# A change to a kernel

A Trainium2 kernel in raw Bass. Each change is traced through the code before it is run; then its result is given, and at the end why.

## The inputs

From the reference program:

~~~python
D_MODEL = 1024
BATCH = 1
SEQ = 512
DEPTH = 1
CHUNK = 64
S5_WIDTH = 512
S5_GROUP = 16
S5_GROUPS = S5_WIDTH // S5_GROUP
S5_STATE = 64
DT_MIN = 1e-3
DT_MAX = 1e-1
MLA_HEADS = 8
QK_NOPE = 64
QK_ROPE = 32
V_HEAD = 64
Q_LORA = 384
KV_LORA = 256
ROPE_THETA = 10000.0
Q_BLOCK = 128
SGU_WIDTH = 512
SGU_GROUPS = 4
SGU_CHUNK = 128
N_BRANCH = 3
BRANCH_WIDTH = 512
FF_HIDDEN = -(-8 * D_MODEL // (3 * 256)) * 256
DEEPNORM_ALPHA = (2 * DEPTH) ** 0.25
DEEPNORM_BETA = (8 * DEPTH) ** -0.25
LN_EPS = 1e-5
RMS_EPS = 1e-6
NEG_INF = -1e30
IN_WIDTHS = (S5_WIDTH, Q_LORA, KV_LORA, QK_ROPE, SGU_WIDTH, SGU_WIDTH, N_BRANCH * D_MODEL)
IN_OFFSETS = tuple(int(o) for o in np.cumsum(IN_WIDTHS)[:-1])
IN_WIDTH = sum(IN_WIDTHS)
_first_inputs = first_inputs
_narrow_inputs = first_inputs
DEPTH_2 = 2
N_MIXERS = 2
N_ATTN_LAYERS = (DEPTH_2 + 1) // 2
N_MLSTM_LAYERS = DEPTH_2 // 2
DIL_CONFIGS = ((128, 1), (512, 4), (2048, 16))
N_GROUPS = len(DIL_CONFIGS)
ATTN_HEADS = 8
def setup_inputs(seed=0):
    out = dict(first_inputs(seed))
    for name, value in second_inputs(seed + 1).items():
        if name != "x":
            out[name + "_2"] = value
    return out
def setup_inputs(seed=0):
    import zlib
    import numpy as np
    out = dict(_drawn_inputs(seed))
    spreads = {}
    factors = {'s5_b_glu': 8.0,
     'attn_norm_2': 8.0,
     'attn_w_in_2': 8.0,
     'attn_w_out_2': 8.0,
     'mlstm_norm_2': 64.0,
     'mlstm_w_in_2': 64.0,
     'mlstm_conv_w_2': 200.0,
     'mlstm_conv_b_2': 200.0,
     'mlstm_ig_bias_2': 200.0,
     'mlstm_fg_bias_2': 200.0,
     'mlstm_head_gain_2': 200.0,
     'mlstm_w_out_2': 64.0,
     'ffn_norm_2': 8.0,
     'ffn_w_in_2': 8.0,
     'ffn_w_out_2': 8.0}
    for name, (base, spread) in spreads.items():
        noise = np.random.default_rng([zlib.crc32(name.encode()), seed]).standard_normal(out[name].shape)
        drawn = base * np.exp(spread * noise) if base else spread * noise
        out[name] = jnp.asarray(drawn.astype(out[name].dtype))
    for name, factor in factors.items():
        out[name] = (out[name] * factor).astype(out[name].dtype)
    return out
~~~

## The kernel

This version passes the check below. Parts that the changes do not touch are left out, as marked.

~~~python
from contextlib import ExitStack
import numpy as np
import concourse.bass as bass
from concourse import mybir
F32 = mybir.dt.float32
F32R = mybir.dt.float32r
I32 = mybir.dt.int32
ALU = mybir.AluOpType
ACT = mybir.ActivationFunctionType
AX = mybir.AxisListType
P = 128
SEQ = 512
TB = SEQ // P
D = 1024
KD = D // P
FF = 2816
FFH = FF // P // 2
# ... lines 18 to 28 left out
RUNS = [("w_proj", 8, 18), ("w_mla_v", 8, 1), ("w_mla_head", 5, 8), ("w_merge_a", 12, 16), ("w_glu", 8, 2),
        ("w_merge_b", 12, 8),
        ("w_mix_out", 8, 8),
        ("w_ff0_in_a", 8, 22), ("w_ff0_out_a", 11, 8), ("w_ff0_in_b", 8, 22), ("w_ff0_out_b", 11, 8),
        ("w_att", 0, 64), ("w_att_out", 8, 8),
# ... lines 34 to 41 left out
COLS = {}
_c = 0
for _name, _n in [("b_ada", 48), ("b_proj", 14), ("b_gate", 24), ("b_glu", 4), ("s5_d", 4), ("q_norm", 3),
# ... lines 45 to 47 left out
    COLS[_name] = _c
    _c += _n
N_COLS = _c
SWAP16 = [(i + 16) % 32 for i in range(32)]
RES = {"mix": 0, "ff0": 1, "att": 3, "ff1": 4, "ml": 6, "ff2": 7}
SQ = {"ln0": 0, "ln1": 1, "att": 2, "ff1": 3, "ml": 4, "ff2": 5, "final": 6}
H_SPLIT = {"mix": 8, "ff0": 16, "att": 24, "ff1": 32, "ml": 40, "head": 48, "ff2": 56}
# ... lines 55 to 62 left out
def pick(a, i):
    if isinstance(i, int):
        return a[:, i, :]
    return a[:, bass.ds(i, 1), :].rearrange("p a b -> p (a b)")
def col(a, i):
    return a[:, i:i + 1] if isinstance(i, int) else a[:, bass.ds(i, 1)]
def two_blocks(nc, t, out):
    ctx = ExitStack()
    with ctx:
        def sb(name, shape, dt=F32):
            return ctx.enter_context(nc.sbuf_tensor(name, shape, dt))
        def bank(name, n=1):
# ... lines 75 to 79 left out
        S = Sems()
# ... lines 81 to 86 left out
        cols = sb("cols", [P, N_COLS])
        ada = sb("ada", [P, 48])
# ... lines 89 to 125 left out
        rot_sum = at(52, "rot_sum", [P, P])
        v_h = rstd[:].rearrange("p (b n) -> p b n", b=TB)
        m_p = [at(52.5 + 2 * i, f"m_p{i}", [P, SEQ]) for i in range(2)]
# ... lines 129 to 152 left out
        merged = [at(16 * i, f"merged{i}", [P, KD, SEQ], F32R) for i in range(2)]
        sig = [at(92 + 2 * i, f"sig{i}", [P, SEQ]) for i in range(2)]
        partial = [at((48, 76)[i], f"partial{i}", [P, 4, SEQ]) for i in range(2)]
        u_hi = at(0, "u_hi", [P, FFH, SEQ], F32R)
        u_lo = at(22, "u_lo", [P, FFH, SEQ], F32R)
        ff_s = at(44, "ff_s", [P, SEQ])
        o_hi = at(0, "o_hi", [P, KD, SEQ], F32R)
        o_lo = at(16, "o_lo", [P, KD, SEQ], F32R)
# ... lines 161 to 194 left out
        gg = bank("gg", 2)
# ... lines 196 to 199 left out
        be = bank("be")
        bf = bank("bf")
        v_banks = [g[0], g[1], be[:], bf[:]]
# ... lines 203 to 206 left out
        def wait(eng, name, value):
            if isinstance(value, int):
                if value > 0:
                    eng.wait_ge(S[name], value)
            else:
                eng.wait_ge(S[name], value)
                if eng is not nc.tensor and eng is not nc.sync:
                    eng.nop(nofuse=True)
# ... lines 215 to 220 left out
        def _(sp):
            def load(name, size, index, u, slot):
                wait(sp, "units_split", u - N_RAW + 1)
                src = t[name][index] if isinstance(index, int) else t[name][bass.ds(index, 1)].rearrange("a p n -> p (a n)")
                sp.dma_start(raw[slot][:, 0:size * P], src).then_inc(S[f"raw_landed{slot}"], 16)
            def load_ada(n, slot, slots=2):
                wait(sp, "ada_used", n + (1 - slots))
                src = t["w_ada"][n] if isinstance(n, int) else t["w_ada"][bass.ds(n, 1)].rearrange("a p k n -> p (a k) n")
# ... lines 229 to 259 left out
        def _(pool):
# ... lines 261 to 279 left out
            def s5_and_merge():
# ... lines 281 to 304 left out
                def chunk(it, last=False):
                    for j in range(4):
# ... lines 307 to 310 left out
                        if not (last and j == 3) and not (isinstance(n, int) and n == 0):
# ... lines 312 to 340 left out
        def _(pe):
            def cols_mm(dst, slot, kb, xs, k0=0, used=True, split_after=None, between=None):
                for k in range(kb):
                    if split_after is not None:
                        pe.wait_ge(S["h_split"], split_after + k + 1)
                    if between is not None:
                        between(k)
                    blk = slice((k0 + k) * P, (k0 + k + 1) * P)
                    pe.matmul(dst, w_hi[slot][:, blk], xs[0][:, k, :], start=k == 0, stop=False)
                    pe.matmul(dst, w_hi[slot][:, blk], xs[1][:, k, :], start=False, stop=False)
                    mm = pe.matmul(dst, w_lo[slot][:, blk], xs[0][:, k, :], start=False, stop=k == kb - 1)
                if used:
                    mm.then_inc(S["units_used"], 1)
                return mm
            def rows_mm(slot, ks, width, xs, first, last, nat=nat):
                for j, k in enumerate(ks):
                    blk = slice(j * width, (j + 1) * width)
                    for b in range(TB):
# ... lines 359 to 362 left out
                        mm = pe.matmul(dst, xs[0][:, k, tok], w_lo[slot][:, blk], start=False,
                                       stop=last and j == len(ks) - 1)
                mm.then_inc(S["units_used"], 1)
            def ready(u):
                pe.wait_ge(S["units_split"], u + 1)
            def token_sums(name):
                for b in range(TB):
                    mm = pe.matmul(be[:, b:b + 1], tb[:, b * P:(b + 1) * P], ones[:, 0:1], start=True, stop=True)
                mm.then_inc(S[name], 1)
            def sum_squares(nth):
                pe.wait_ge(S["sq_added"], nth * 8 + 8)
                token_sums("sq_summed")
            def sum_tokens(nth):
                pe.wait_ge(S["x_summed"], nth)
                token_sums("ln_sum")
            def token_rows(nth):
                pe.wait_ge(S["colv_ready"], nth)
                for b in range(TB):
                    mm = pe.matmul(bf[:, b * P:(b + 1) * P], colv[:, b:b + 1].to_broadcast([P, P]), ident[:],
                                   start=True, stop=True)
                mm.then_inc(S["rows_ready"], 1)
            def residual(name, kb, xs, nth, **first):
                u0 = FIRST[name]
                def pair(i):
                    for s in range(2):
                        ready(i * 2 + (u0 + s))
                        wait(pe, "res_added", i * 2 + (nth * 8 + s - 1))
                        cols_mm(g[(u0 + s) % 2], (u0 + s) % 2, kb, xs, **(first if isinstance(i, int) and s == 0 else {}))
                peeled(pe, 4, pair)
            def feed_forward(n):
# ... lines 393 to 402 stand in the diff
                        cols_mm(g[u0 % 2], u0 % 2, 8, (h_hi, h_lo),
# ... lines 404 to 413 stand in the diff
            for n in range(16):
                mm = pe.matmul(be[:, n:n + 1], ada_sum[:, n * P:(n + 1) * P], ones[:, 0:1], start=True, stop=True)
            mm.then_inc(S["ada_mm"], 1)
            def proj_pair(i):
                for s in range(2):
                    ready(i * 2 + s)
                    wait(pe, "proj_out", i * 2 + (s - 1))
                    cols_mm(g[s], s, 8, (h_hi, h_lo), split_after=0 if isinstance(i, int) and s == 0 else None)
            peeled(pe, 7, proj_pair)
            for n, (dst, src) in enumerate(((bf, ta), (be, tb))):
                pe.wait_ge(S["mla_sq"], n + 1)
                if n == 1:
                    pe.wait_ge(S["ada_1"], 1)
                pe.matmul(dst[:], ones[:], src[:], start=True, stop=True).then_inc(S["mla_sum"], 1)
# ... lines 428 to 441 stand in the diff
            for q in range(4):
                for n in range(TB):
                    mm = pe.matmul(nat[q][:, n * P:(n + 1) * P], vnat[:, n, q * P:(q + 1) * P], sgu_w[:, q, :],
                                   start=True, stop=True)
                mm.then_inc(S["sgu_mm"], 1)
            ready(18)
            pe.wait_ge(S["ckv_split"], 1)
            pe.wait_ge(S["kpe_read"], 1)
            pe.wait_ge(S["ada_2"], 1)
            rows_mm(0, (0, 1), 512, ckvn, True, True, nat=v_banks)
            pe.wait_ge(S["cq_split"], 1)
            pe.wait_ge(S["v_mla_out"], 1)
            pe.wait_ge(S["sgu_out"], 4)
            def mla_in(h, p):
                ready(h + FIRST["w_mla_head"])
                wait(pe, "mla_q_out", h)
                wait(pe, "mla_k_out", h)
                slot = (FIRST["w_mla_head"] + p) % 2
                cols_mm(g[0], slot, 3, cqn, 0, used=False)
                cols_mm(g[1], slot, 2, ckvn, 3)
            def mla_pair(i, last=False):
                def scores(b, p):
                    e, n = i * 8 + (2 * b + p), (b + 1) * P
                    if b == 0:
                        pe.wait_ge(S["mla_q_out"], i * 2 + (p + 1))
                        pe.wait_ge(S["mla_k_out"], i * 2 + (p + 1))
                    wait(pe, "mla_scored", e - 1)
                    pe.matmul([ba, bb][p][:, 0:n], q_t[p][:, b * P:n], k_t[p][:, 0:n], start=True, stop=True)\
                      .then_inc(S["mla_scores"], 1)
                def turn(b, p):
# ... lines 472 to 474 left out
                    for k in range(b + 1):
                        mm = pe.transpose([bc, bd][p][:, k * P:(k + 1) * P], m_p[p][:, k * P:(k + 1) * P], ident[:])
                    mm.then_inc(S["mla_turned"], 1)
                def values(b, p):
# ... lines 479 to 483 left out
                    for k in range(b + 1):
                        mm = pe.matmul(be[64 * p:64 * p + 64, b * P:(b + 1) * P], v_h[:, k, 64 * p:64 * p + 64],
                                       m_pt[p][:, k * P:(k + 1) * P], start=k == 0, stop=k == b)
                    mm.then_inc(S["mla_values"], 1)
# ... lines 488 to 508 left out
                    pe.wait_ge(S["s5_b_staged"], c + 1)
                rows = slice(32 * j, 32 * j + 32)
                wait(pe, "s5_turned", n)
                pe.matmul(ba, s5_bs[rows, 0, :], s5_us[rows, :], start=True, stop=True)
                pe.matmul(bb, s5_bs[rows, 1, :], s5_us[rows, :], start=True, stop=True).then_inc(S["s5_bu"], 1)
            def s5_outputs(n, j, c):
                rows = slice(32 * j, 32 * j + 32)
                if j == 0:
                    pe.wait_ge(S["s5_c_staged"], c + 1)
                    wait(pe, "s5_y_read", c)
                pe.wait_ge(S["s5_hr"], n + 1)
                pe.matmul(bc[rows, :], s5_cs[:, 0, j, :], s5_hr[:], start=True, stop=False)
                pe.wait_ge(S["s5_hi"], n + 1)
                pe.matmul(bc[rows, :], s5_cs[:, 1, j, :], s5_hi[:], start=False, stop=True).then_inc(S["s5_y"], 1)
            def s5_chunk(it, last=False):
                for j in range(4):
                    n = it * 4 + j
                    slot = (FIRST["w_merge_a"] + j) % 2
                    if not (isinstance(n, int) and n == 0):
                        s5_outputs(n - 1, (j - 1) % 4, it if j else it - 1)
                    ready(n + FIRST["w_merge_a"])
                    wait(pe, "gate_sig", n - 1)
                    cols_mm(g[j % 2], slot, 8, (h_hi, h_lo), 0, used=False)
                    if not (last and j == 3):
                        s5_inputs(n + 1, (j + 1) % 4, it if j < 3 else it + 1)
                    wait(pe, "gate_mul", n - 1)
                    cols_mm([be[:], bf[:]][j % 2], slot, 4, (y_mla, y_sgu)[j % 2], 8)
            pe.wait_ge(S["mla_o"], 4)
            s5_inputs(0, 0, 0)
            s5_chunk(0)
            with pe.Fori(1, 3) as it:
# ... lines 540 to 546 stand in the diff
                    ready(u)
# ... lines 548 to 554 stand in the diff
            pe.wait_ge(S["glu_out"], 4)
            u0 = FIRST["w_merge_b"]
            def merge_two(i):
                for s in range(2):
                    ready(i * 2 + (u0 + s))
                    wait(pe, "gate_sig", i * 2 + (15 + s))
                    wait(pe, "gate_mul", i * 2 + (15 + s))
                    cols_mm(g[s], (u0 + s) % 2, 8, (h_hi, h_lo), 0, used=False)
# ... lines 563 to 570 stand in the diff
                sum_squares(SQ[f"ln{nth}"])
                token_rows(2 + 2 * nth)
            layer_norm(0)
            feed_forward(0)
            sum_tokens(2)
            layer_norm(1)
            sum_squares(SQ["att"])
            token_rows(5)
            def project(h, s):
                u0 = FIRST["w_att"]
                ready(h * 8 + (u0 + s))
                wait(pe, "att_copied", h * 6 + (s - 1))
                cols_mm(g[s % 2], (u0 + s) % 2, 8, (h_hi, h_lo),
                        split_after=H_SPLIT["att"] - 8 if isinstance(h, int) and h + s == 0 else None)
            def project_values(h):
                u0 = FIRST["w_att"]
                wait(pe, "att_scored", h * 4)
                wait(pe, "att_pt", h * 4)
                for s in range(2):
                    ready(h * 8 + (u0 + 6 + s))
                    rows_mm((u0 + 6 + s) % 2, range(4 * s, 4 * s + 4), 384, (h_hi, h_lo), s == 0, s == 1)
            def scores(a, p, r):
                if r == 0:
                    pe.wait_ge(S["att_roped"], a * 6 + 6)
                    pe.wait_ge(S["att_v_out"], a + 1)
                wait(pe, "att_scored", a * 4 + r)
                tok = slice(r * P, (r + 1) * P)
                pe.matmul(ba, qk[p][:, 0, tok], qk[p][:, 1, :], start=True, stop=True)
                pe.matmul(bb[:, 0:P], qk[p][:, 2, tok], qk[p][:, 3, tok], start=True, stop=True)
                pe.matmul(bb[:, P:2 * P], qk[p][:, 4, tok], qk[p][:, 5, tok], start=True, stop=True)\
                  .then_inc(S["att_scores"], 1)
            def turn(a, r):
                pe.wait_ge(S["att_norm"], a * 4 + (r + 1))
                wait(pe, "att_pt", a * 4 + r)
                for k in range(6):
                    mm = pe.transpose(bcd[:, k * P:(k + 1) * P], a_p[r % 2][:, k * P:(k + 1) * P], ident[:])
                mm.then_inc(S["att_turned"], 1)
            def values(a, p, r):
                pe.wait_ge(S["att_pt"], a * 4 + (r + 1))
                if r == 0:
                    wait(pe, "att_o", a)
                for k in range(6):
                    v = v_a[p][:, k, 0:P] if k < 4 else v_a[p][:, r, (k - 3) * P:(k - 2) * P]
                    mm = pe.matmul(be[:, r * P:(r + 1) * P], v, a_pt[r % 2][:, k * P:(k + 1) * P], start=k == 0, stop=k == 5)
                mm.then_inc(S["att_values"], 1)
            def att_step(a, p, s):
                if 1 < s < 6:
                    values(a, p, s - 2)
                if s < 4:
                    scores(a, p, s)
                if 0 < s < 5:
                    turn(a, s - 1)
            def att_two(i):
                for p in range(2):
                    h = i * 2 + p
                    for s in range(6):
                        project(h, s)
                        if not (isinstance(h, int) and h == 0):
                            att_step(h - 1, 1 - p, s)
                    project_values(h)
# ... lines 631 to 638 stand in the diff
            sum_squares(SQ["ml"])
            token_rows(7)
            u0 = FIRST["w_ml"]
            ready(u0)
            pe.wait_ge(S["res_added"], RES["ff1"] * 8 + 16)
            cols_mm(g[u0 % 2], u0 % 2, 8, (h_hi, h_lo), split_after=H_SPLIT["ml"] - 8)
            def conv_pair(i):
                for s in range(2):
                    ready(i * 2 + (u0 + 1 + s))
                    wait(pe, "conv_in", i * 2 + (s - 1))
                    if isinstance(i, int) and s == 1:
                        pe.wait_ge(S["gates_read"], 1)
                    cols_mm(g[(u0 + 1 + s) % 2], (u0 + 1 + s) % 2, 8, (h_hi, h_lo))
            peeled(pe, 4, conv_pair)
            for half in range(2):
                for q in range(4):
                    u = u0 + 9 + 4 * half + q
                    ready(u)
                    if half and q == 0:
                        pe.wait_ge(S["ml_v_out"], 1)
                    rows_mm(u % 2, (2 * q, 2 * q + 1), 512, (h_hi, h_lo), q == 0, q == 3)
            pe.wait_ge(S["g_rows"], 1)
            for n in range(10):
                mm = pe.transpose(bf[:, 8 * n:8 * n + 8], g_c[:, n, :], ident[0:8, 0:8])
            mm.then_inc(S["g_cols"], 1)
            pe.wait_ge(S["ml_v_out"], 2)
            uo = u0 + 17
            def square_sums(n, slot):
                pe.wait_ge(S["head_squared"], n + 1)
                for b in range(TB):
                    mm = pe.matmul(col(g[1], n * TB + b), sq[slot][:, b * P:(b + 1) * P], ones[:, 0:1], start=True, stop=True)
                mm.then_inc(S["head_summed"], 1)
            def ml_two(it):
                pe.wait_ge(S["ml_staged"], it + 1)
                for p in range(2):
# ... lines 674 to 679 left out
                    for j in range(4):
                        if j == 2:
                            ready(h + uo)
                            wait(pe, "og_copied", h)
                            cols_mm(g[0], (uo + p) % 2, 8, (h_hi, h_lo))
# ... lines 685 to 687 left out
                    if not (isinstance(h, int) and h == 0):
                        square_sums(h - 1, 1 - p)
                    if p == 0 and isinstance(it, int):
# ... lines 691 to 693 left out
                    for j in range(4):
# ... lines 695 to 697 left out
                        pe.matmul(be[:, j * P:SEQ], v_st[:, j, p * P:(p + 1) * P], sm_t[:, s0:s0 + w], start=j == 0, stop=j == 3)
                        mm = pe.matmul(bf[:, j * P:SEQ], ones[:], sm_t[:, s0:s0 + w], start=j == 0, stop=j == 3)
                    mm.then_inc(S["ml_num"], 1)
            peeled(pe, 4, ml_two)
            square_sums(7, 1)
            spread = [ba, bb, bc, bd, be[:], bf[:]]
            def head_rows(n):
                for b in range(TB):
                    r = ml_r[:, n * TB + b:n * TB + b + 1]
                    mm = pe.matmul(spread[n % 6][:, b * P:(b + 1) * P], r.to_broadcast([P, P]), ident[:], start=True, stop=True)
                mm.then_inc(S["head_rows"], 1)
# ... lines 709 to 714 left out
            residual("w_ml_out", 8, (h_hi, h_lo), RES["ml"], split_after=H_SPLIT["head"] - 8, between=last_rows)
# ... lines 716 to 721 left out
        def _(act):
# ... lines 723 to 734 left out
            for dst, name in ((cols[:], "cols"), (ident[:], "ident")):
# ... lines 736 to 741 left out
            def proj_pair(i):
                for s in range(2):
                    wait(act, "units_used", i * 2 + (s + 1))
                    act.activation(pick(proj, i * 2 + s), g[s], ACT.Identity,
                                   bias=col(cols, i * 2 + (COLS["b_proj"] + s))).then_inc(S["proj_out"], 1)
            peeled(act, 7, proj_pair)
            wait(act, "fills", 1)
            for n, (src, width) in enumerate(((bf, 384), (be, 256))):
# ... lines 750 to 756 left out
            for dst, name in ((cs_mla, "cs_mla"), (rot_sum, "rot_sum"), (mla_mask, "mla_mask")):
# ... lines 758 to 764 left out
            wait(act, "kpe_mm", 1)
# ... lines 766 to 784 left out
            def mla_pair(i):
# ... lines 786 to 790 left out
                act.activation(v_h, v_mla[:, :, slice(i * P, i * P + P) if isinstance(i, int) else bass.ds(i * P, P)], ACT.Copy)\
                   .then_inc(S["mla_v_out"], 1)
                def expo(b, p):
                    e, n = i * 8 + (2 * b + p), (b + 1) * P
                    wait(act, "mla_scored", e + 1)
                    act.activation(m_p[p][:, 0:n], m_p[p][:, 0:n], ACT.Exp, scale=-1.0, bias=m_st[:, 0, 2 * b + p:2 * b + p + 1],
# ... lines 797 to 817 left out
            def k_col(r, n):
                return s5_k[:, r, n:n + 1] if isinstance(n, int) else s5_k[:, r, bass.ds(n, 1)]
            def part(a, n):
                return slice(a, a + n) if isinstance(a, int) else bass.ds(a, n)
# ... lines 822 to 854 left out
            def gate_bias(it, j):
                return col(cols, it * 6 + (COLS["b_gate"] + 3 * (j // 2) + 1 + j % 2))
# ... lines 857 to 869 left out
            def s5_chunk(it, last=False):
                for j in range(4):
                    n = it * 4 + j
                    first, final = isinstance(n, int) and n == 0, last and j == 3
                    if not first:
                        gate(n - 1, (j - 1) % 4, gate_bias(it, j - 1) if j else
                             col(cols, it * 6 + (COLS["b_gate"] - 6 + 5)))
# ... lines 877 to 880 left out
                    if j == 1 and not (isinstance(it, int) and it == 0):
# ... lines 882 to 893 left out
            for n in range(4):
# ... lines 895 to 900 left out
                act.activation(sq[n % 2][:], g[n % 2], ACT.Sigmoid, bias=col(cols, COLS["b_glu"] + n)).then_inc(S["glu_sig"], 1)
            def merge_two(i):
                for s in range(2):
                    wait(act, "units_used", i * 2 + (FIRST["w_merge_b"] + s + 1))
                    wait(act, "gate_mul", i * 2 + (15 + s))
                    act.activation(sq[s][:], g[s], ACT.Sigmoid, bias=col(cols, i * 6 + (COLS["b_gate"] + 3 * s)))\
# ... lines 907 to 914 left out
            def deviation(nth, eps):
                wait(act, "sq_summed", nth + 1)
                act.activation(colv[:], be[:, 0:TB], ACT.Sqrt, scale=1.0 / D, bias=eps[:]).then_inc(S["std"], 1)
            def feed_forward(n):
                for half, ab in enumerate("ab"):
                    u0 = FIRST[f"w_ff{n}_in_{ab}"]
                    j0 = (n * 2 + half) * FFH
                    def one(i):
                        wait(act, "units_used", i * 2 + (u0 + 1))
                        wait(act, "ff_mul", i + j0)
                        act.activation(ff_s[:], g[u0 % 2], ACT.Silu).then_inc(S["ff_silu"], 1)
                    peeled(act, FFH, one)
# ... lines 927 to 939 left out
            for k in range(KD):
                wait(act, "x_normed", k + 1)
                act.activation(x[:, k, :], (rstd, ta)[k % 2][:], ACT.Identity, scale=col(cols, COLS["ln2_g"] + k),
                               bias=col(cols, COLS["ln2_b"] + k))
                act.drain()
                wait(act, "sq_added", SQ["att"] * 8 + k - 1)
                act.activation(sq[k % 2][:], x[:, k, :], ACT.Square).then_inc(S["sq_ready"], 1)
            deviation(SQ["att"], eps_rms)
            high_parts(H_SPLIT["att"] - 8, by_residue)
# ... lines 949 to 975 left out
            def att_two(i):
                for p in range(2):
                    h = i * 2 + p
                    for s in range(6):
                        copy_projection(h, p, s)
                        if not (isinstance(h, int) and h == 0):
# ... lines 982 to 986 left out
            squares(SQ["ff1"], "res_added", RES["att"] * 8 + 1, 1)
# ... lines 988 to 990 left out
            squares(SQ["ml"], "res_added", RES["ff1"] * 8 + 9, 1)
# ... lines 992 to 998 left out
            act.activation(g_ig[:], gb[0:8, :], ACT.Identity, bias=cols[0:8, COLS["ig_b"]:COLS["ig_b"] + 1])
# ... lines 1000 to 1005 left out
            def conv_pair(i):
                for s in range(2):
# ... lines 1008 to 1012 left out
                    act.activation(pick(ml_qk, n), ta[:], ACT.Silu, bias=col(cols, i * 2 + (COLS["conv_b"] + s)))\
# ... lines 1014 to 1016 left out
            for half in range(2):
                wait(act, "units_used", u0 + 13 + 4 * half)
                for b in range(TB):
                    act.activation(ml_v[:, b, 512 * half:512 * half + 512], nat[b], ACT.Copy)
# ... lines 1021 to 1028 left out
            def ml_two(it):
                wait(act, "ml_num", it * 2)
                ds = (lambda a, n: slice(a, a + n)) if isinstance(it, int) else bass.ds
# ... lines 1032 to 1037 left out
                for p in range(2):
# ... lines 1039 to 1051 left out
                    if not (isinstance(h, int) and h == 0):
# ... lines 1053 to 1065 left out
            squares(SQ["ff2"], "res_added", RES["ml"] * 8 + 1, 1)
# ... lines 1067 to 1069 left out
            squares(SQ["final"], "res_added", RES["ff2"] * 8 + 9, 1)
# ... lines 1071 to 1075 left out
        def _(v):
# ... lines 1077 to 1080 left out
            def c1(name, k=0):
                return cols[:, COLS[name] + k:COLS[name] + k + 1]
# ... lines 1083 to 1088 left out
            def ada_chunk(n, s, landed):
                wait(v, f"ada_landed{s}", landed)
                dst = ada_sum[:, n * ADA_COLS:(n + 1) * ADA_COLS] if isinstance(n, int) else ada_sum[:, bass.ds((n - 8) * ADA_COLS, ADA_COLS)]
# ... lines 1092 to 1098 left out
            wait(v, "ada_mm", 1)
            v.tensor_tensor(ada[:, 0:16], be[:, 0:16], cols[:, COLS["b_ada"]:COLS["b_ada"] + 16], ALU.add)
            v.drain()
            v.tensor_scalar(ada[:, 8:16], ada[:, 8:16], 1.0, None, ALU.add).then_inc(S["ada_1"], 1)
# ... lines 1103 to 1117 left out
            def modulated(shift, scale, after):
                split_input(lambda k, dst: v.tensor_scalar(dst, x[:, k, :], ada[:, scale + k:scale + k + 1],
                                                           ada[:, shift + k:shift + k + 1], ALU.mult, ALU.add), after)
# ... lines 1121 to 1125 left out
            ada_chunks(4, 8)
            wait(v, "proj_out", 5)
            for k0, k1, dst in ((0, 3, ta), (3, 5, tb)):
                v.tensor_tensor(dst[:], proj[:, k0, :], proj[:, k0, :], ALU.mult)
                v.drain()
                for k in range(k0 + 1, k1):
                    v.tensor_tensor(rstd[:], proj[:, k, :], proj[:, k, :], ALU.mult)
                    v.drain()
                    v.tensor_tensor(dst[:], dst[:], rstd[:], ALU.add)
                    v.drain()
                v.drain().then_inc(S["mla_sq"], 1)
            ada_chunks(8, 12)
            for n, (k0, k1, dst, name) in enumerate(((0, 3, cqn, "q_norm"), (3, 5, ckvn, "kv_norm"))):
                wait(v, "mla_std", n + 1)
                v.reciprocal(sq[n][:], sq[n][:])
                v.drain()
                for k in range(k0, k1):
                    v.scalar_tensor_tensor(rstd[:], proj[:, k, :], c1(name, k - k0), sq[n][:], ALU.mult, ALU.mult)
                    v.drain()
                    split(dst[0][:, k - k0, :], dst[1][:, k - k0, :], rstd[:])
                    v.drain()
                v.drain().then_inc(S[("cq_split", "ckv_split")[n]], 1)
            wait(v, "sgu_consts", 32)
            wait(v, "units_used", 18)
            for b in range(TB):
                v.tensor_tensor(vnat[:, b, :], nat[b], sgu_rows[:, 0, :], ALU.add)
            v.drain().then_inc(S["vnat_read"], 1)
            v.memset(sgu_w[64:128, :, 0:64], 0.0)
            v.drain().then_inc(S["sgu_wmask"], 1)
            wait(v, "mla_consts", 48)
# ... lines 1156 to 1167 stand in the diff
            v.drain()
            for b in range(TB):
                v.bn_aggr(mv[:, b, :], bst[:, b, :])
            v.drain().then_inc(S["sgu_stats"], 1)
            wait(v, "sgu_std", 1)
            v.reciprocal(sgu_r[:], sgu_r[:])
            v.drain()
            for b in range(TB):
                v.tensor_scalar(vnat[:, b, :], vnat[:, b, :], mv[:, b, 0:1], sgu_r[:, b:b + 1], ALU.subtract, ALU.mult)
                v.drain()
                v.tensor_tensor(vnat[:, b, :], vnat[:, b, :], sgu_rows[:, 1, :], ALU.mult)
# ... lines 1179 to 1184 stand in the diff
                    v.tensor_copy(tb[:], sq[0][:])
                else:
                    v.tensor_tensor(tb[:], tb[:], sq[k % 2][:], ALU.add)
                v.drain().then_inc(S["sq_added"], 1)
            def residual(name, nth, gain, k0, squares=None, sums=False):
                u0 = FIRST[name]
                def tile(k, s):
                    wait(v, "units_used", k + (u0 + 1))
                    v.scalar_tensor_tensor(pick(x, k), g[(u0 + s) % 2], col(gain, k + k0), pick(x, k), ALU.mult, ALU.add)\
                     .then_inc(S["res_added"], 1)
                if squares is None and not sums:
                    def pair(i):
                        for s in range(2):
                            tile(i * 2 + s, s)
                    peeled(v, 4, pair)
                    return
                for k in range(KD):
                    tile(k, k % 2)
                    if squares is not None:
                        if k:
                            add_square(squares, k - 1)
                        continue
                    v.drain()
                    if k == 1:
                        v.tensor_tensor(tb[:], x[:, 0, :], x[:, 1, :], ALU.add)
                    elif k:
                        v.tensor_tensor(tb[:], tb[:], x[:, k, :], ALU.add)
                if squares is not None:
                    add_square(squares, KD - 1)
                else:
                    v.drain().then_inc(S["x_summed"], 1)
            def feed_forward(n, gain, k0, **last):
                for half, ab in enumerate("ab"):
                    u0 = FIRST[f"w_ff{n}_in_{ab}"]
                    j0 = (n * 2 + half) * FFH
                    def one(i):
                        wait(v, "units_used", i * 2 + (u0 + 2))
                        wait(v, "ff_silu", i + (j0 + 1))
                        v.tensor_tensor(ta[:], ff_s[:], g[(u0 + 1) % 2], ALU.mult).then_inc(S["ff_mul"], 1)
                        v.drain()
                        split(pick(u_hi, i), pick(u_lo, i), ta[:])
                        v.drain().then_inc(S["u_split"], 1)
                    peeled(v, FFH, one)
                    residual(f"w_ff{n}_out_{ab}", RES[f"ff{n}"] + half, gain, k0, **(last if half else {}))
# ... lines 1229 to 1237 left out
            def layer_norm(nth, name):
                wait(v, "ln_sum", nth + 1)
                v.tensor_scalar(colv[:], be[:, 0:TB], 1.0 / D, None, ALU.mult)
# ... lines 1241 to 1277 left out
            def mla_pair(i):
# ... lines 1279 to 1282 left out
                def score(b, p):
# ... lines 1284 to 1286 left out
                    v.tensor_tensor_reduce(m_p[p][:, 0:n], [ba, bb][p][:, 0:n], mla_mask[:, SEQ - n:SEQ],
                                           -MLA_SCALE, 3e38, ALU.add, ALU.min, m_st[:, 0, 2 * b + p:2 * b + p + 1])\
                     .then_inc(S["mla_scored"], 1)
                def norm(b, p):
# ... lines 1291 to 1295 left out
                    v.tensor_scalar(m_p[p][:, 0:n], m_p[p][:, 0:n], r, None, ALU.mult).then_inc(S["mla_norm"], 1)
# ... lines 1297 to 1303 left out
                v.tensor_copy(hi, be[:])
                v.drain()
                v.tensor_tensor(lo, be[:], hi, ALU.subtract)
# ... lines 1307 to 1354 left out
            def s5_tile(n, j):
                c_r, c_i, r, i = rstd[:], tb[:], s5_gr[j % 2][:], s5_gi[j % 2][:]
                cs, sn = s5_cos[j % 2][:], s5_sin[j % 2][:]
                mag = (s5_k[:, 3, n:n + 1] if isinstance(n, int) else s5_k[:, 3, bass.ds(n, 1)]).to_broadcast([P, SEQ])
# ... lines 1359 to 1375 left out
                v.tensor_tensor(s5_gc[:], i, cs, ALU.mult)
                v.drain().then_inc(S["s5_g"], 1)
                v.tensor_tensor(c_r, r, cs, ALU.mult)
                v.tensor_tensor(c_i, i, sn, ALU.mult)
                v.drain()
                wait(v, "s5_y", n)
                v.tensor_tensor(s5_hr[:], c_r, c_i, ALU.subtract)
                v.drain().then_inc(S["s5_hr"], 1)
            def gated(n, j, tile):
                wait(v, "gate_sig", n + 1)
                if j % 2 == 0:
                    v.tensor_tensor(tile, sig[0][:], be[:], ALU.mult).then_inc(S["gate_mul"], 1)
                else:
                    v.drain()
                    v.tensor_tensor(rstd[:], sig[1][:], bf[:], ALU.mult).then_inc(S["gate_mul"], 1)
                    v.drain()
                    v.tensor_tensor(tile, tile, rstd[:], ALU.add)
                    v.drain()
            def s5_y(c):
                wait(v, "s5_y", c * 4 + 4)
                u = pick(proj, c + 6)
                v.scalar_tensor_tensor(u, u, col(cols, c + COLS["s5_d"]), bc, ALU.mult, ALU.add)\
                 .then_inc(S["s5_y_read"], 1)
            def s5_chunk(it):
                for j in range(4):
                    n = it * 4 + j
                    s5_tile(n, j)
                    if not (isinstance(n, int) and n == 0):
                        gated(n - 1, (j - 1) % 4, pick(partial[(1, 0, 0, 1)[j]], it - 1 if j == 0 else it))
                        if j == 0:
# ... lines 1406 to 1416 stand in the diff
                v.drain()
                split(y_s5[0][:, n, :], y_s5[1][:, n, :], ta[:])
                v.drain().then_inc(S["glu_out"], 1)
            def merge_two(i):
                for s in range(2):
                    k = i * 2 + s
                    wait(v, "gate_sig", i * 2 + (17 + s))
                    v.tensor_tensor(ta[:], sq[s][:], nat[s], ALU.mult).then_inc(S["gate_mul"], 1)
                    v.drain()
                    tt(ta[:], ta[:], pick(partial[s], i), ALU.add)
                    split(pick(merged[0], k), pick(merged[1], k), ta[:])
                    v.drain().then_inc(S["merged"], 1)
            peeled(v, 4, merge_two)
            residual("w_mix_out", RES["mix"], ada, 16, sums=True)
            layer_norm(0, "ln1")
            gain, shift = (cols[:, COLS[n]:COLS[n] + 8] for n in ("ln1_g", "ln1_b"))
            tt(ln_cols[:, 0, :], gain, ada[:, 32:40], ALU.mult)
            tt(ln_cols[:, 1, :], shift, ada[:, 32:40], ALU.mult)
            tt(ln_cols[:, 1, :], ln_cols[:, 1, :], ada[:, 24:32], ALU.add)
            ts(ln_cols[:, 2, :], gain, ALPHA, None, ALU.mult)
            ts(ln_cols[:, 3, :], shift, ALPHA, None, ALU.mult)
            def norm_and_modulate(k, dst):
                v.tensor_tensor(sq[k % 2][:], x[:, k, :], bf[:], ALU.mult)
                v.drain()
                v.tensor_scalar(dst, sq[k % 2][:], ln_cols[:, 0, k:k + 1], ln_cols[:, 1, k:k + 1], ALU.mult, ALU.add)
            split_input(norm_and_modulate, H_SPLIT["ff0"] - 8)
            feed_forward(0, ada, 40, sums=True)
            layer_norm(1, "ln2")
            for k in range(KD):
                v.tensor_tensor((rstd, ta)[k % 2][:], x[:, k, :], bf[:], ALU.mult)
                v.drain().then_inc(S["x_normed"], 1)
                if k:
                    add_square(SQ["att"], k - 1)
            add_square(SQ["att"], KD - 1)
            rms_split(3, 5, "att_norm", H_SPLIT["att"] - 8, order=by_residue, natural=lambda a: a.rearrange("p (l r) -> p l r", r=4))
# ... lines 1452 to 1454 left out
            ts(a0, a0, cols[0:32, COLS["inv_freq"]:COLS["inv_freq"] + 1], None, ALU.mult)
# ... lines 1456 to 1463 left out
            ts(rope_s[:], rope_s[:], cols[0:32, COLS["rot_sign"]:COLS["rot_sign"] + 1], None, ALU.mult)
# ... lines 1465 to 1485 left out
            def head_out(a):
                wait(v, "att_values", a * 4 + 4)
                hi, lo = (pick(o, a).rearrange("p (l r) -> p l r", r=4) for o in (o_hi, o_lo))
                v.tensor_copy(hi, by_residue(be[:]))
                v.drain()
                v.tensor_tensor(lo, by_residue(be[:]), hi, ALU.subtract)
                v.drain().then_inc(S["att_o"], 1)
            def att_two(i):
                for p in range(2):
                    h = i * 2 + p
                    for s in range(6):
                        if isinstance(h, int) and h == 0:
# ... lines 1498 to 1508 left out
                    if not (isinstance(h, int) and h == 0):
# ... lines 1510 to 1515 left out
            residual("w_att_out", RES["att"], one_col, 0, squares=SQ["ff1"])
# ... lines 1517 to 1522 left out
            ts(g_lf[:], g_lf[:], cols[0:8, COLS["fg_b"]:COLS["fg_b"] + 1], None, ALU.add)
# ... lines 1524 to 1546 left out
            def conv_pair(i):
                for s in range(2):
# ... lines 1549 to 1551 left out
                    tap = lambda k: col(cols, i * 8 + (COLS["conv_w"] + 4 * s + k))
# ... lines 1553 to 1562 left out
            def ml_two(it):
                for p in range(2):
# ... lines 1565 to 1584 left out
                    v.tensor_tensor(pick(ml_h, h), be[:], ta[:], ALU.mult)
# ... lines 1586 to 1591 left out
            def normed(k, dst):
                wait(v, "head_rows", k + 1)
                v.scalar_tensor_tensor(dst, ml_h[:, k, :], c1("head_gain", k), [ba, bb, bc, bd, be[:], bf[:]][k % 6],
# ... lines 1595 to 1598 left out
            residual("w_ml_out", RES["ml"], one_col, 0, squares=SQ["ff2"])
# ... lines 1600 to 1614 left out
def _layout(i):
# ... lines 1616 to 1645 left out
    o["w_mix_out"] = _blocks(i["w_out"][0])
    ffs = [(i["ffn_w_in"][0], i["ffn_w_out"][0])] + [(i["ffn_w_in_2"][n], i["ffn_w_out_2"][n]) for n in (0, 1)]
    for n, (wi, wo) in enumerate(ffs):
        a = _blocks(wi).reshape(2, 2, FFH, P, 1024).transpose(1, 2, 0, 3, 4).reshape(2, 2 * FFH, P, 1024)
        for half, ab in enumerate("ab"):
            o[f"w_ff{n}_in_{ab}"] = a[half]
            o[f"w_ff{n}_out_{ab}"] = _blocks(wo[half * FFH * P:(half + 1) * FFH * P])
# ... lines 1653 to 1655 left out
    o["w_att_out"] = _blocks(i["attn_w_out_2"][0])
# ... lines 1657 to 1662 left out
    def put(name, a):
        c[:, COLS[name]:COLS[name] + a.shape[1]] = a
    put("b_ada", _cols(i["b_ada"][0])); put("b_proj", _cols(bp)); put("b_gate", b_gate)
# ... lines 1666 to 1675 left out
    c[0:32, COLS["inv_freq"]] = cat([freq, freq])
    c[0:16, COLS["rot_sign"]], c[16:32, COLS["rot_sign"]] = -1.0, 1.0
    c[0:8, COLS["ig_b"]], c[0:8, COLS["fg_b"]] = i["mlstm_ig_bias_2"][0], i["mlstm_fg_bias_2"][0]
    o["cols"] = c
# ... lines 1680 to 1690 left out
    o["rot_sum"] = r
# ... lines 1692 to 1740 left out
~~~

## The check

Each version is built for the chip and then run in the instruction-level simulator with its race detector on. The run must end, and the outputs must be finite and agree with the reference within bounds. A version can fail by a data race, a semaphore race, a deadlock, NaN or inf, wrong values, a read of memory that it has not written, or a refusal by the build. The simulator fills memory that was never written with NaN and refuses most reads of bytes that still belong to an earlier tile. The race detector takes semaphore waits and drains, with what follows from them, as order. Queue order serves between TensorE's matmuls and transposes, except in the row-tile case below; on another engine it does not order a compute instruction's write after an earlier compute instruction's read, whatever the distance. It also counts as data races, when nothing orders them, two engines on one PSUM bank and 32-partition quadrant, reads included; two matmuls from different row tiles of one tiling mode into one bank and quadrant; and two Pool instructions in which different Q7 cores both read or both write the same 16 partitions, the cores being counted from each operand's start partition. A wait on an engine's compute instruction covers its earlier compute instructions. Most reads of SBUF or PSUM bytes last written under another tensor's name are refused, padding included.

## Change 1, to the kernel above

~~~diff
--- before.py
+++ after.py
@@ -393,10 +393,8 @@
                 for half, ab in enumerate("ab"):
                     u0 = FIRST[f"w_ff{n}_in_{ab}"]
                     j0 = (n * 2 + half) * FFH
-                    if half == 0:
-                        pe.wait_ge(S["res_added"], RES[f"ff{n}"] * 8)
-                    else:
-                        pe.wait_ge(S["res_added"], (RES[f"ff{n}"] + 1) * 8)
+                    added = (RES[f"ff{n}"] + half) * 8
+                    pe.wait_ge(S["res_added"], added - 1)
                     def gate_up(i):
                         ready(i * 2 + u0)
                         wait(pe, "ff_silu", i + j0)
@@ -404,10 +402,14 @@
                                 split_after=H_SPLIT[f"ff{n}"] - 8 if half == 0 and isinstance(i, int) else None)
                         ready(i * 2 + (u0 + 1))
                         wait(pe, "ff_mul", i + j0)
+                        if isinstance(i, int):
+                            pe.wait_ge(S["res_added"], added)
                         cols_mm(g[(u0 + 1) % 2], (u0 + 1) % 2, 8, (h_hi, h_lo))
                     peeled(pe, FFH, gate_up)
-                    pe.wait_ge(S["u_split"], j0 + FFH)
-                    residual(f"w_ff{n}_out_{ab}", FFH, (u_hi, u_lo), RES[f"ff{n}"] + half)
+                    def hidden(k):
+                        if k in (0, FFH - 1):
+                            pe.wait_ge(S["u_split"], j0 + FFH - (k == 0))
+                    residual(f"w_ff{n}_out_{ab}", FFH, (u_hi, u_lo), RES[f"ff{n}"] + half, between=hidden)
             pe.wait_ge(S["consts"], CONSTS * 16)
             pe.wait_ge(S["fills"], 1)
             pe.wait_ge(S["ada_used"], 8)
@@ -428,14 +430,14 @@
             for u in range(4):
                 ready(14 + u)
                 rows_mm(u % 2, (2 * u, 2 * u + 1), 512, (h_hi, h_lo), u == 0, u == 3)
+            pe.wait_ge(S["kpe_cs"], 1)
+            pe.matmul(g[0], rot_sum[:], m_p[0][:], start=True, stop=True).then_inc(S["kpe_mm"], 1)
             pe.wait_ge(S["ada_used"], 24)
             pe.wait_ge(S["ada_1"], 1)
             pe.wait_ge(S["mla_std"], 2)
             for n in range(16, 48):
                 mm = pe.matmul(be[:, n:n + 1], ada_sum[:, (n - 16) * P:(n - 15) * P], ones[:, 0:1], start=True, stop=True)
             mm.then_inc(S["ada_mm"], 1)
-            pe.wait_ge(S["kpe_cs"], 1)
-            pe.matmul(g[0], rot_sum[:], m_p[0][:], start=True, stop=True).then_inc(S["kpe_mm"], 1)
             pe.wait_ge(S["vnat_done"], 1)
             pe.wait_ge(S["sgu_wmask"], 1)
             pe.wait_ge(S["vnat_read"], 1)
@@ -540,7 +542,6 @@
                 s5_chunk(it)
             s5_chunk(3, last=True)
             s5_outputs(15, 3, 3)
-            pe.wait_ge(S["z_split"], 4)
             for n in range(4):
                 u = FIRST["w_glu"] + n // 2
                 if n % 2 == 0:
@@ -548,7 +549,8 @@
                 if n == 0:
                     pe.wait_ge(S["gate_sig"], 16)
                 wait(pe, "glu_sig", n - 1)
-                mm = cols_mm(g[n % 2], u % 2, 4, z, 4 * (n % 2), used=n % 2 == 1)
+                mm = cols_mm(g[n % 2], u % 2, 4, z, 4 * (n % 2), used=n % 2 == 1,
+                             between=lambda k: pe.wait_ge(S["z_split"], k + 1))
                 if n % 2 == 0:
                     mm.then_inc(S["glu_mm"], 1)
             pe.wait_ge(S["glu_sig"], 4)
@@ -563,8 +565,7 @@
                     cols_mm(nat[s], (u0 + s) % 2, 4, y_s5, 8)
             peeled(pe, 4, merge_two)
             pe.wait_ge(S["gate_sig"], 24)
-            pe.wait_ge(S["merged"], 8)
-            residual("w_mix_out", 8, merged, RES["mix"])
+            residual("w_mix_out", 8, merged, RES["mix"], between=lambda k: pe.wait_ge(S["merged"], k + 1))
             sum_tokens(1)
             def layer_norm(nth):
                 token_rows(1 + 2 * nth)
@@ -631,8 +632,7 @@
             peeled(pe, 4, att_two)
             for s in range(6):
                 att_step(7, 1, s)
-            pe.wait_ge(S["att_o"], 8)
-            residual("w_att_out", 8, (o_hi, o_lo), RES["att"])
+            residual("w_att_out", 8, (o_hi, o_lo), RES["att"], between=lambda k: pe.wait_ge(S["att_o"], k + 1))
             sum_squares(SQ["ff1"])
             token_rows(6)
             feed_forward(1)
@@ -1156,12 +1156,6 @@
             wait(v, "proj_out", 6)
             v.tensor_tensor(m_p[0][:], proj[:, 5, :], cs_mla[:], ALU.mult)
             v.drain().then_inc(S["kpe_cs"], 1)
-            wait(v, "ada_mm", 2)
-            v.tensor_tensor(ada[:, 16:48], be[:, 16:48], cols[:, COLS["b_ada"] + 16:COLS["b_ada"] + 48], ALU.add)
-            v.drain()
-            v.tensor_scalar(ada[:, 16:24], ada[:, 16:24], 1.0, None, ALU.add)
-            v.tensor_scalar(ada[:, 32:48], ada[:, 32:48], 1.0, None, ALU.add)
-            v.drain().then_inc(S["ada_2"], 1)
             wait(v, "vnat_gelu", 1)
             for b in range(TB):
                 v.bn_stats(bst[:, b, :], vnat[:, b, :])
@@ -1179,6 +1173,12 @@
                 v.drain()
                 v.tensor_tensor(vnat[:, b, :], vnat[:, b, :], sgu_rows[:, 2, :], ALU.add)
             v.drain().then_inc(S["vnat_done"], 1)
+            wait(v, "ada_mm", 2)
+            v.tensor_tensor(ada[:, 16:48], be[:, 16:48], cols[:, COLS["b_ada"] + 16:COLS["b_ada"] + 48], ALU.add)
+            v.drain()
+            v.tensor_scalar(ada[:, 16:24], ada[:, 16:24], 1.0, None, ALU.add)
+            v.tensor_scalar(ada[:, 32:48], ada[:, 32:48], 1.0, None, ALU.add)
+            v.drain().then_inc(S["ada_2"], 1)
             def add_square(nth, k):
                 wait(v, "sq_ready", nth * 8 + k + 1)
                 if k == 0:
@@ -1406,11 +1406,13 @@
                             s5_y(it - 1)
             peeled(v, 4, s5_chunk)
             s5_y(3)
-            gated(15, 3, partial[1][:, 3, :])
-            for n in range(4):
+            def split_z(n):
                 wait(v, "s5_gelu", n + 1)
                 split(z[0][:, n, :], z[1][:, n, :], proj[:, 6 + n, :])
                 v.drain().then_inc(S["z_split"], 1)
+            for n in range(4):
+                split_z(n)
+            gated(15, 3, partial[1][:, 3, :])
             for n in range(4):
                 wait(v, "glu_sig", n + 1)
                 v.tensor_tensor(ta[:], proj[:, 6 + n, :], sq[n % 2][:], ALU.mult)
~~~

### Trace

1. Hunks in order.
   - PE `feed_forward`, entry: the `res_added` wait falls to `added - 1`, with `added` awaited before the first up matmul. Banks `g[0]`, `g[1]`.
   - PE `feed_forward`, exit: the whole `u_split` wait becomes `between=hidden`. `u_hi`, `u_lo`, and `g` through `residual`.
   - PE: the `kpe_cs` wait and the `rot_sum` matmul into `g[0]` move before the ada matmuls into `be`.
   - PE GLU: one `z_split` wait of 4 becomes a wait of `k + 1` per k.
   - PE mix output: `merged` is awaited per k.
   - PE attention output: `att_o` is awaited per k.
   - Vector: the `ada[:, 16:48]` block moves from after `kpe_cs` to after `vnat_done`.
   - Vector: `split_z` for n = 0..3 goes before `gated(15, ...)`.

2. Unit numbers, counting from `RUNS`: w_proj 0..17, w_mla_v 18, heads 19..26, merge_a 27..42, glu 43..44, merge_b 45..52, mix_out 53..60, ff0_in_a 61..82, ff0_out_a 83..90, ff0_in_b 91..112, ff0_out_b 113..120, att 121..184, att_out 185..192. An `in` run has 22 units and an `out` run 8, so each feed-forward start has the same parity as its neighbours: for ff0, odd.

3. Feed-forward entry. Question: can the first gate matmul overwrite a residual tile not yet read? Take ff0, half 1: `added` = (1+1)*8 = 16, so the first wait is 15. Residual ff0_out_a has u0 = 83: tile 0 in `g[1]`, tile 6 in `g[1]`, tile 7 in `g[0]`. The gate uses `g[91 % 2]` = `g[1]`, last read by tile 6, whose increment makes the count 15. The up matmul uses `g[0]` and waits for 16 at `i` = 0. In half 0 of ff0 the wait of 7 is followed by 8, with mix_out at 53, the same parity. Only Vector increments `res_added`. Entry is ordered.

4. Entry, another buffer: u_hi of half 1 is rewritten by Vector `split`, while the residual of half 0 read it on PE. Vector's `tile(7, 1)` waits for `units_used` of the last residual unit before it enters `one(0)`. That closes it.

5. Feed-forward exit, the data. `hidden(0)` waits for `u_split` of j0 + 10, `hidden(10)` for j0 + 11. With half 0 of ff0, j0 = 0: after 10 increments tiles 0..9 are split, and k = 0..9 read just these; k = 10 waits for the eleventh. `between` goes to the peeled integer trip with s = 0, so later tiles follow the full wait. The operands are covered.

6. Feed-forward exit, the destination. The removed wait for j0 + 11 also covered the readers of the `g` banks. Last trip, `i` = 10: the gate unit is 61 + 20 = 81, written to `g[61 % 2]` = `g[1]`; ScalarE reads it with `act.activation(ff_s[:], g[u0 % 2], ACT.Silu).then_inc(S["ff_silu"], 1)`, bringing `ff_silu` to 11. The up unit is 82, into `g[0]`, read by Vector, bringing `ff_mul` to 11 and then `u_split` to 11.
   The next PE work is `residual`, `pair(0)`, s = 0: `ready(83)`, `wait(pe, "res_added", 8 - 1 + 0)`, then `cols_mm(g[83 % 2], ...)`, that is `g[1]`. Its k = 0 matmul with `start=True` waits only for `u_split` 10.

7. Question: does anything order the eleventh Silu's read of `g[1]` before that matmul?
   - `u_split` 10 is Vector's increment at `i` = 9; it follows `ff_silu` 10, not 11.
   - The up matmul of `i` = 10 waits `ff_mul` of 10 and `ready(82)`; the gate matmul of `i` = 10 waited `ff_silu` of 10. Neither needs the eleventh Silu.
   - `res_added` of 7 was satisfied long before.
   - `ready(83)` needs unit 83 split into the weight slot. Reuse of that slot naturally depends on unit 81's matmul having finished, which is the event that starts the Silu, not its end. The splitting lines are left out; nothing printed ties them to ScalarE's Silu.
   So no printed line orders the read. The first wait implying `ff_silu` 11 is `hidden(10)`, reached after 30 matmuls into `g[1]`.

8. The engines and partitions: ScalarE reads all 128 partitions of the bank and PE writes all 128. The Trainium skill's PSUM page states that a TensorE write and a ScalarE read on one bank and quadrant at once raise a collision, and the hardware does not arbitrate. The intervening up matmuls give time, but no semaphore. This pair recurs in each half of each feed-forward, since 22 is even. It is an unordered access pair under the stated check.

9. The moved rope matmul. Question: is `g[0]` free? Tile 12 of the projection sits there, needing `proj_out` 13. Vector reaches `kpe_cs` after waiting `mla_std` 2, which ScalarE gives after its whole `proj_pair` series, so all 14 reads precede it. `rot_sum` and the mask arrive under `mla_consts` 48, awaited before `kpe_cs`. Units 14..17 finish earlier on PE, so no cycle forms. Closed.

10. The moved ada block. PE issues the second `ada_mm` increment before it waits for `vnat_done`, so Vector waiting later for `ada_mm` 2 cannot block it. `be` is next rewritten by `rows_mm(..., nat=v_banks)`, which still waits `ada_2`. `sgu_stats` and `vnat_done` do not use `ada`. No deadlock there.

11. `z_split` per k: n = 0 waits 1, 2, 3, 4 before reading `z[..][:, k]`; later n wait for values already reached. The first GLU write to `g[0]` still follows `gate_sig` 16. Where `z` lies, and what the ScalarE GELU waits for, is left out; the earlier split against gate 15's operands is therefore not decided here.

12. Mix output: `merged` k + 1 covers tile k, and `gate_sig` 24 still covers ScalarE's reads of `g`. Attention output: `att_o` k + 1 covers head k; the projections in `g` were consumed before `scores(7, ...)` passed `att_roped` 48. Unlike the feed-forward exit, both retain a wait for the bank's last reader.

13. Weighing. The entry, the rope move and the ada move close. The feed-forward exit leaves the eleventh Silu's read of `g[1]` unordered with the first output matmul. Finite values would probably still be right in time, but the race detector needs an order and none exists. The forecast is a data race on the `g` bank, first in ff0 half a.

Verdict before the run: it fails with a data race (chance of passing: 5 in 100).

### Result

The version failed with a data race.

~~~text
PsumBankConflict: PSUM bank conflict (core 0): PE WRITE(gg) and the earlier Activation READ(gg) both use PSUM bank 1, partitions 0-31, and nothing orders them: the earlier instruction is Activation instruction #340 and engine PE is only synchronized with Activation instructions through #339.
Prior Instruction I-9430 : ACT Activation out=[dt.float32@ff_s_112_set:[[512, 128], [1, 512]]] in=[dt.float32@gg_set+512:[[1024, 128], [1, 512]], 0, 1, 0] func=ActivationFunctionType.Silu  update:S[ff_silu]++1
Current Instruction I-4486 :  PE Matmult wait:S[u_split]>=10 out=[dt.float32@gg_set+512:[[1024, 128], [1, 512]]] in=[dt.float32r@u_hi_110_set:[[5632, 128], [1, 512]], dt.float32r@w_hi1_set:[[1536, 128], [1, 128]]] start_tensor_calc=True stop_tensor_calc=False tile_size=(128, 128) tile_position=(0, 0) 
~~~

## Trying a fix

Steps 6 and 7 found this. The message's PE write to `gg_set+512` is `g[1]`, waiting only for `u_split` 10. Activation #340 is the eleventh Silu, while PE knows only #339. A `ff_silu` wait for `j0 + FFH` at k = 0 supplies the missing order.

~~~diff
--- before.py
+++ after.py
@@ -408,4 +408,6 @@
                     peeled(pe, FFH, gate_up)
                     def hidden(k):
+                        if k == 0:
+                            pe.wait_ge(S["ff_silu"], j0 + FFH)
                         if k in (0, FFH - 1):
                             pe.wait_ge(S["u_split"], j0 + FFH - (k == 0))
~~~

All four halves now wait for the eleventh Silu before `g[1]` is overwritten. `g[0]` is next written after `hidden(10)`, whose `u_split` count covers Vector's last read. The Silu needs only the finished gate unit and `ff_mul` `j0 + 10`, so no cycle forms. The failure came at the first feed-forward exit, so the earlier hunks likely ran clean. The `att_o` waits and the later entries remain the risk, and by count they close. Chance of passing: 90 in 100.

The patched version passed the check.

The pass confirms that the added `ff_silu` wait closes the race in every half; the patched version was not run on a chip. The try's count of four halves is wrong: `RES` and `_layout` name three feed-forwards, ff0 to ff2, so there are six halves, and the wait in the shared `feed_forward` serves each; the PE call for ff2 stands in left-out lines. It cures the fault and adds only the missing order: tiles 0 to 9 may still be read at `u_split` `j0 + 10`. It gives up starting the first output matmul before the eleventh Silu ends. The other hunks passed together, and no run tested one of them alone.

## Why change 1 failed

The deciding rule, that two engines on one bank and quadrant need an order, is in the check and on the Trainium skill's PSUM page. Before the change the full `u_split` wait protected the bank, since Vector's trip 10 waits for `ff_silu` `j0 + 11`. The hazard is real, but the up unit's 24 matmuls lie between, so whether the two overlap on a chip is not settled; not run.

The trace in hindsight. Steps 6 and 7 decided it, and they hold: they separated the destination bank from the operands and traced `u_split` 10 back to `ff_silu` 10.

Step 7's remark on `ready(83)` rested on left-out lines; the message settles that no order came from there. Step 8's recurrence in ff1 and ff2 rests on the left-out part of `RUNS`. Step 11 left open the earlier `split_z`; the patched version keeps it, which settles it for the check only.

To carry over. When a wait on a later stage is loosened to start an accumulation early, check the destination bank as well as the operands: the dropped counts may have been the only proof that another engine finished reading that bank.
